# A change to a kernel

A Trainium2 kernel in Tile. Each change is traced through the code before it is run; then its result is given, and at the end why.

## The inputs

From the reference program:

~~~python
D_MODEL = 1024
BATCH = 1
SEQ = 2048
DEPTH = 2
GRID_W = 64
CTX_LEN = 256
N_MIXERS = 2
BLK = 128
WINDOW = 128
ROPE_BASE = 10000.0
EPS = 1e-6
NEG_INF = -1e30
A_HEADS = 16
A_KV_HEADS = 4
A_GROUP = A_HEADS // A_KV_HEADS
A_HEAD_DIM = 64
A_WIDTH = A_HEADS * A_HEAD_DIM
A_KV_WIDTH = A_KV_HEADS * A_HEAD_DIM
A_IN = A_WIDTH + 2 * A_KV_WIDTH + A_WIDTH
B_HEADS = 16
B_NOPE = 64
B_ROPE = 32
B_V = 64
B_Q_RANK = 256
B_KV_RANK = 128
B_WIDTH = B_HEADS * B_V
B_IN = B_Q_RANK + B_KV_RANK + B_ROPE + B_WIDTH
kernel_name = "hybrid_swa_sink_mla_dit_prefix"
_drawn_inputs = setup_inputs
def setup_inputs(seed: int = 0) -> dict:
    key = jax.random.key(seed)
    ks = jax.random.split(key, 24)
    f = jnp.float32
    D = D_MODEL
    def w(k, shape, fan_in):
        return jax.random.normal(k, shape, f) * fan_in ** -0.5
    def gain(k, n):
        return 1.0 + 0.02 * jax.random.normal(k, (n,), f)
    return {
        "x": jax.random.normal(ks[0], (BATCH, SEQ, D), f),
        "c": jax.random.normal(ks[1], (BATCH, D), f),
        "ctx": jax.random.normal(ks[2], (BATCH, CTX_LEN, D), f),
        "c_ctx": jax.random.normal(ks[3], (D,), f),
        "norm_g_0": gain(ks[4], D),
        "ada_w_0": w(ks[5], (D, 3 * D), D),
        "ada_b_0": 0.02 * jax.random.normal(ks[6], (3 * D,), f),
        "a_w_in_0": w(ks[7], (D, A_IN), D),
        "a_sinks_0": 0.5 * jax.random.normal(ks[8], (A_HEADS,), f),
        "a_w_o_0": w(ks[9], (A_WIDTH, D), A_WIDTH),
        "norm_g_1": gain(ks[10], D),
        "ada_w_1": w(ks[11], (D, 3 * D), D),
        "ada_b_1": 0.02 * jax.random.normal(ks[12], (3 * D,), f),
        "b_w_in_1": w(ks[13], (D, B_IN), D),
        "b_q_norm_1": gain(ks[14], B_Q_RANK),
        "b_w_uq_1": w(ks[15], (B_Q_RANK, B_HEADS * (B_NOPE + B_ROPE)), B_Q_RANK),
        "b_kv_norm_1": gain(ks[16], B_KV_RANK),
        "b_w_ukv_1": w(ks[17], (B_KV_RANK, B_HEADS * (B_NOPE + B_V)), B_KV_RANK),
        "b_w_o_1": w(ks[18], (B_WIDTH, D), B_WIDTH),
        "final_g": gain(ks[19], D),
    }
def setup_inputs(seed=0):
    import zlib
    import numpy as np
    out = dict(_drawn_inputs(seed))
    spreads = {}
    factors = {'norm_g_0': 8.0,
     'ada_b_0': 3.583,
     'a_sinks_0': 8.0,
     'norm_g_1': 8.0,
     'ada_b_1': 4.819,
     'b_q_norm_1': 8.0,
     'b_kv_norm_1': 8.0,
     'final_g': 2.824}
    for name, (base, spread) in spreads.items():
        noise = np.random.default_rng([zlib.crc32(name.encode()), seed]).standard_normal(out[name].shape)
        drawn = base * np.exp(spread * noise) if base else spread * noise
        out[name] = __import__('jax').numpy.asarray(drawn.astype(out[name].dtype))
    for name, factor in factors.items():
        out[name] = (out[name] * factor).astype(out[name].dtype)
    return out
~~~

## The kernel

This version passes the check below. Parts that the changes do not touch are left out, as marked.

~~~python
from contextlib import ExitStack
import concourse.bass as bass
import concourse.tile as tile
from concourse import mybir
from concourse.masks import make_identity
from concourse._compat import with_exitstack
F32 = mybir.dt.float32
F32R = mybir.dt.float32r
F16 = mybir.dt.float16
BF16 = mybir.dt.bfloat16
AF = mybir.ActivationFunctionType
ALU = mybir.AluOpType
AX = mybir.AxisListType
PSUM = bass.MemoryType.PSUM
DRAM = bass.MemoryType.DRAM
D = 1024
KT = 8
S = 2048
C = 256
T = S + C
NT = T // 128
# ... lines 22 to 24 left out
ET = mybir.EngineType
ORDERED = {ET.PE, ET.Activation, ET.DVE, ET.Pool}
@with_exitstack
def body(ctx: ExitStack, tc: tile.TileContext, x, c, ctxt, c_ctx, norm_g_0, ada_w_0, ada_b_0,
# ... lines 29 to 31 left out
    V, A, G, PE = nc.vector, nc.scalar, nc.gpsimd, nc.tensor
    def dma(out, in_, eng=None):
        f = [a.bitcast(F32) if a.dtype == F32R else a for a in (out, in_)]
        (eng or nc.sync).dma_start(out=f[0], in_=f[1])
    def mk(name, bufs=1, side="left", space=None):
        return tc.alloc_tile_pool(name=name, bufs=bufs, side=side, reuse_waits="tile",
                                  **({} if space is None else dict(space=space)))
# ... lines 39 to 41 left out
    const = ctx.enter_context(tc.tile_pool(name="const", bufs=1))
# ... lines 43 to 45 left out
    ident = const.tile([128, 128], F32, name="ident", tag="ident")
# ... lines 47 to 50 left out
    vinv = const.tile([128, 1], F32, name="vinv", tag="vinv")
    q2_d = [dtile(f"q2d{g}", [16, 128, 384], F32R) for g in range(NT // 3)]
    kk_d = dtile("kkd", [4, 128, 2, T], F32R)
    vv_d = [dtile(f"vvd{t}", [128, 256]) for t in range(NT)]
    ga_d = [dtile(f"gad{t}", [128, 8, 384]) for t in range(NT // 3)]
    x1_d = [dtile(f"x1d{t}", [128, D]) for t in range(NT)]
# ... lines 57 to 65 left out
        V.tensor_scalar(out=ms, in0=ss, scalar1=1.0 / n, scalar2=EPS, op0=ALU.mult, op1=ALU.add)
        r0 = pool.tile([128, 1], F32, name=name + "r", tag=name + "r")
        G.tensor_tensor(out=r0, in0=ms, in1=mhalf, op=ALU.pow)
        t = pool.tile([128, 1], F32, name=name + "t", tag=name + "t")
        V.tensor_tensor(out=t, in0=r0, in1=r0, op=ALU.mult)
        V.tensor_tensor(out=t, in0=t, in1=ms, op=ALU.mult)
        V.tensor_scalar(out=t, in0=t, scalar1=-0.5, scalar2=1.5, op0=ALU.mult, op1=ALU.add)
        V.tensor_tensor(out=t, in0=t, in1=r0, op=ALU.mult)
        return t
    def split_w(raw, h, l):
        G.tensor_scalar(out=h, in0=raw, scalar1=1.0, scalar2=0.0, op0=ALU.mult, op1=ALU.add)
        G.tensor_tensor(out=l, in0=raw, in1=h.bitcast(F32), op=ALU.subtract)
# ... lines 78 to 95 left out
        return pst_1.tile([128, 4, 128], F32, name="pt", tag="pt")
    def cond(pool):
        cs = pool.tile([16, 128], F32, name="cs", tag="cs", bufs=1)
        dma(out=cs[0:8], in_=c.rearrange("o (k p) -> (o k) p", p=128))
        dma(out=cs[8:16], in_=c_ctx.rearrange("(k p) -> k p", p=128))
        A.activation(out=cs, in_=cs, func=AF.Silu)
        p = bank()
        PE.transpose(out=p[:, 0, 0:16], in_=cs, identity=ident[0:16, 0:16])
        V.tensor_copy(out=silT, in_=p[:, 0, 0:16])
# ... lines 105 to 109 left out
        V.tensor_tensor(out=both[:, :, 2:4], in0=sil, in1=both[:, :, 0:2].bitcast(F32), op=ALU.subtract)
        V.tensor_copy(out=upper[:, :, 2:4], in_=zero.rearrange("p (k s) -> p k s", s=2))
# ... lines 112 to 119 left out
        dma(out=b[0:2].rearrange("p n c -> p (n c)"), in_=ada_b_0[0:2048].partition_broadcast(2), eng=A)
        dma(out=g.rearrange("p n c -> p (n c)"), in_=norm_g_0.partition_broadcast(4), eng=A)
# ... lines 122 to 140 left out
        V.tensor_tensor(out=row, in0=p[0:4, :], in1=row, op=ALU.add)
# ... lines 142 to 147 left out
        V.tensor_copy(out=cols, in_=p[:, :, 0:2])
        V.tensor_tensor(out=cols, in0=p[:, :, 2:4], in1=cols, op=ALU.add)
    ones = x_1.tile([128, 1], F32R, name="ones", tag="ones", bufs=1)
    V.tensor_scalar(out=ones, in0=ident[:, 0:1], scalar1=0.0, scalar2=1.0, op0=ALU.mult, op1=ALU.add)
    def ada1(layer, n):
        ada_w, ada_b, norm_g = ((ada_w_0, ada_b_0, norm_g_0), (ada_w_1, ada_b_1, norm_g_1))[layer]
        ns = slice(n * 512, (n + 1) * 512)
        hs = slice((n % 2) * 512, (n % 2 + 1) * 512)
        conds = range(2 if n < 4 or layer == 0 else 1)
        acc = [x_1.tile([128, 512], F32, name=f"adacc{s}", tag=f"adacc{s}", bufs=1) for s in conds]
# ... lines 158 to 167 left out
        dma(out=rows[:, 0, :], in_=ada_b[ns].unsqueeze(0))
# ... lines 169 to 186 left out
        V.tensor_reduce(out=m[:, 0:1], in_=vmx[:, 0], axis=AX.X, op=ALU.max)
        V.tensor_reduce(out=m[:, 1:2], in_=vmx[:, 1], axis=AX.X, op=ALU.min)
        V.tensor_scalar(out=m[:, 1:2], in0=m[:, 1:2], scalar1=-1.0, scalar2=None, op0=ALU.mult)
        V.tensor_tensor(out=m[:, 0:1], in0=m[:, 0:1], in1=m[:, 1:2], op=ALU.max)
        p = bank()
        PE.transpose(out=p[0:1, 0, :], in_=m[:, 0:1], identity=ident)
        r = small_1.tile([1, 128], F32, name="vr", tag="vr", bufs=1)
        V.reduce_max(out=r[:, 0:1], in_=p[0:1, 0, :], axis=AX.X)
        V.tensor_scalar(out=r[:, 0:1], in0=r[:, 0:1], scalar1=1e-30, scalar2=2.0 ** -14, op0=ALU.max, op1=ALU.mult)
        V.tensor_copy(out=r[:, 1:128], in_=r[:, 0:1].broadcast_to([1, 127]))
        p = bank()
        PE.transpose(out=p[:, 0, 0:1], in_=r, identity=ident[0:1, 0:1])
        V.tensor_copy(out=vinv, in_=p[:, 0, 0:1])
        V.reciprocal(out=vsc, in_=vinv)
    hts, tabs = {}, {}
    def modulated(g):
        xs = []
        def load(j):
            xt = work_1.tile([128, D], F32, name="xt", tag="xt", bufs=3)
# ... lines 206 to 217 left out
        def turned(k):
            if k == 0:
                hts[g] = [hp_1.tile([128, KT, 384], F32R, name=nm, tag=nm) for nm in ("hH", "hL")]
            hH, hL = hts[g]
            p = bank()
            for j in range(3):
                PE.transpose(out=p[:, j, :], in_=xs[j][:, k * 128:(k + 1) * 128], identity=ident)
            p = p.rearrange("p a b -> p (a b)")
            tmp = work_1.tile([128, 384], F32, name="tmp", tag="tmp")
            for s, lo, hi in ((1, 0, 256), (0, 256, 384)) if g == 0 else ((0, 0, 384),):
                ca, cb = [cols_0[:, i, k, s:s + 1] for i in (1, 0)]
                A.activation(out=hH[:, k, lo:hi], in_=p[:, lo:hi], func=AF.Identity, bias=cb, scale=ca)
                V.tensor_scalar(out=tmp[:, lo:hi], in0=p[:, lo:hi], scalar1=ca, scalar2=cb, op0=ALU.mult, op1=ALU.add)
            V.tensor_tensor(out=hL[:, k, :], in0=tmp, in1=hH[:, k, :].bitcast(F32), op=ALU.subtract)
        return ([lambda j=j: load(j) for j in range(3)] + [lambda j=j: norm(j) for j in range(3)]
                + [lambda k=k: turned(k) for k in range(KT)])
    COLS = (1024, 0, 512, 1536, 2048)
    ws = {}
    def weights(wi, ks, first=False):
        res = ws.setdefault(wi, {})
        for k in ks:
            raw = x_1.tile([128, 512], F32, name="wraw", tag="wraw", bufs=6)
            dma(out=raw, in_=a_w_in[k * 128:(k + 1) * 128, COLS[wi]:COLS[wi] + 512])
            H = wp_1.tile([128, 512], F32R, name="wH", tag="wH")
            L = wp_1.tile([128, 512], F32R, name="wL", tag="wL")
            if wi > 2:
                split_w(raw, H, L)
            elif first and k % 2 == 0:
                A.copy(out=H[:, 0:256].rearrange("p (w m e) -> p w m e", w=2, e=16),
                       in_=raw[:, 0:256].rearrange("p (m w e) -> p w m e", w=2, e=16))
                A.copy(out=H[:, 256:512], in_=raw[:, 256:512])
                V.tensor_tensor(out=L[:, 0:256].rearrange("p (w m e) -> p w m e", w=2, e=16),
                                in0=raw[:, 0:256].rearrange("p (m w e) -> p w m e", w=2, e=16),
                                in1=H[:, 0:256].rearrange("p (w m e) -> p w m e", w=2, e=16).bitcast(F32),
                                op=ALU.subtract)
                V.tensor_tensor(out=L[:, 256:512], in0=raw[:, 256:512], in1=H[:, 256:512].bitcast(F32),
                                op=ALU.subtract)
            else:
                for u in range(2):
                    us = slice(256 * u, 256 * u + 256)
                    if wi == 0 and u == 1:
                        split_w(raw[:, us], H[:, us], L[:, us])
                    else:
                        split_w(raw[:, us].rearrange("p (m w e) -> p w m e", w=2, e=16),
                                *[a[:, us].rearrange("p (w m e) -> p w m e", w=2, e=16) for a in (H, L)])
            res[k] = (H, L)
    def block(wi, g, c0):
        hH, hL = hts[g]
        wH, wL = [[ws[wi][k][i] for k in range(KT)] for i in range(2)]
        cs_ = slice(c0, c0 + 128)
# ... lines 268 to 273 left out
    def heads(wi, g, u):
        ps_ = []
        def fin():
            cs_, sn = [tabs[g][:, i, :] for i in range(2)]
            t = [work_1.tile([128, 2, 384], F32, name=f"rt{i}", tag=f"rt{i}") for i in range(2)]
            for w in range(2):
                V.tensor_tensor(out=t[0][:, w], in0=ps_[w], in1=cs_, op=ALU.mult)
                V.tensor_tensor(out=t[1][:, w], in0=ps_[1 - w], in1=sn, op=ALU.mult)
            for w, op in enumerate((ALU.subtract, ALU.add)):
                G.tensor_tensor(out=t[0][:, w], in0=t[0][:, w], in1=t[1][:, w], op=op)
            H = work_1.tile([128, 2, 384], F32R, name="qH", tag="qH")
            L = work_1.tile([128, 2, 384], F32R, name="qL", tag="qL")
            A.copy(out=H, in_=t[0])
            V.tensor_tensor(out=L, in0=t[0], in1=H.bitcast(F32), op=ALU.subtract)
# ... lines 288 to 296 left out
        def part(w):
            ps_.append(block(wi, g, 256 * u + 128 * w))
# ... lines 299 to 301 left out
    def values(g, j):
# ... lines 303 to 305 left out
        js = slice(j * 128, (j + 1) * 128)
# ... lines 307 to 312 left out
        A.copy(out=vv, in_=p)
        for i, op in enumerate((ALU.max, ALU.min)):
            V.tensor_reduce(out=vmx[:, i, t:t + 1], in_=p, axis=AX.X, op=op)
        dma(out=vv_d[t], in_=vv)
    def gate_part(wi, g, cb):
        p = block(wi, g, cb * 128)
        gs = x_1.tile([128, 384], F32, name="gs", tag="gs")
        A.activation(out=gs, in_=p, func=AF.Silu)
        dma(out=ga_d[g][:, (wi - 3) * 4 + cb, :], in_=gs)
    def project_in(wi, g):
        if wi == 0:
            return heads(0, g, 0) + [lambda j=j: values(g, j) for j in range(3)]
        if wi < 3:
            return heads(wi, g, 0) + heads(wi, g, 1)
        return [lambda cb=cb: gate_part(wi, g, cb) for cb in range(4)]
    def run(*lists):
        together(*[l for l in lists if l])
# ... lines 330 to 333 left out
    slots = []
# ... lines 335 to 350 left out
    for hf in range(2):
        g0 = 3 * hf
        for wi in range(5 - hf):
            for g in range(g0, g0 + 3):
# ... lines 355 to 357 left out
                if wi == 4 and g == g0 + 2:
                    side = modulated(g0 + 3)
                if g == g0 + 2:
                    weights((wi + 1) % 5, range(4))
                run(project_in(wi, g), side)
            weights((wi + 1) % 5, range(4, KT))
            if hf == 1 and wi == 0:
                value_scale()
            for ln in ADA[hf].get(wi, ()):
                ada1(*ln)
            if hf == 1 and wi == 2:
                rows_1 = small_1.tile([32, 128], F32, name="arows", tag="arows", bufs=1)
                for i in range(2):
                    dma(out=rows_1[16 * i:16 * i + 16], in_=ada_d[1][i, 0:2, :].rearrange("i (k p) -> (i k) p", p=128))
                p = bank()
                PE.transpose(out=p[:, 0, 0:32], in_=rows_1, identity=ident[0:32, 0:32])
                V.tensor_copy(out=cols_1.rearrange("p s i k -> p (s i k)"), in_=p[:, 0, 0:32])
    close(pst_1, small_1, work_1)
# ... lines 376 to 383 stand in the diff
    kws = [w0p_2.tile([128, 2, 384], F32R, name=f"kw{kv}", tag=f"kw{kv}") for kv in range(4)]
    sink = w0p_2.tile([128, 16], F32, name="sink", tag="sink")
# ... lines 386 to 405 stand in the diff
            wt.sort(key=lambda j: (j + 1) % 3)
        return dict(kv=kv, t=t, wt=wt, nw=len(wt) * 128, nk=len(wt) * 128 + 256)
    units = [unit(t, kv) for t in range(NT) for kv in range(4)]
    ogs, rest = {}, []
    def load_unit(u):
        kv, t, wt = u["kv"], u["t"], u["wt"]
        hs = slice(kv * 4, kv * 4 + 4)
        new = [] if not wt else wt if t in (NC_, NT - 1) else [t + 1]
        u["kw"] = kws[kv]
        for i, j in enumerate(new):
            o = (i if t == NT - 1 else (j + 1) % 3) * 128
# ... lines 417 to 521 stand in the diff
    def project(t):
        hold = {}
        ogH, ogL = ogs.pop(t)
        def part(nh, k):
            ns = slice(nh * 512, (nh + 1) * 512)
            if k == 0:
                hold["p"] = psy_2.tile([128, 512], F32, name="py", tag="py")
                if nh == 0:
                    if t in (0, NC_):
                        gates[0] = w1_2.tile([128, D], F32, name="gate", tag="gate")
                        dma(out=gates[0], in_=ada_d[0][1 if t == 0 else 0, 2].partition_broadcast(128))
                    hold["x"] = late_2.tile([128, D], F32, name="xt", tag="xt")
                    dma(out=hold["x"], in_=tok_src(t))
            p, xt = hold["p"], hold["x"]
            PE.matmul(p, ogH[:, k, :], woH[:, k, ns], start=(k == 0), stop=False)
            PE.matmul(p, ogH[:, k, :], woL[:, k, ns], start=False, stop=False)
            PE.matmul(p, ogL[:, k, :], woH[:, k, ns], start=False, stop=(k == KT - 1))
            if k < KT - 1:
                return
            y = late_2.tile([128, 512], F32, name="y", tag="y", bufs=1)
# ... lines 542 to 606 stand in the diff
    ckL = ckp.tile([128, T], F32R, name="ckL", tag="ckL")
    late_3 = mk("b1l")
    small_3 = mk("b1s", 2)
    work_3 = mk("b1k")
    w2_3 = mk("b1w2")
    wp_3 = mk("b1c")
    hp_3 = mk("b1h", 2)
    x2_3 = mk("b1x", 2)
    pst_3 = mk("b1pt", 3, space=PSUM)
    psm_3 = mk("b1pm", 3, space=PSUM)
    wH = w2_3.tile([128, KT, 416], F32R, name="wbH", tag="wbH")
    wL = w2_3.tile([128, KT, 416], F32R, name="wbL", tag="wbL")
    def split_in(raw, h, l, eng):
        A.copy(out=h, in_=raw)
        eng.tensor_tensor(out=l, in0=raw, in1=h.bitcast(F32), op=ALU.subtract)
    def gate_w(k):
        raw = raw_3[:, (k % 4) * 1024:(k % 4 + 1) * 1024]
        dma(out=raw, in_=b_w_in[k * 128:(k + 1) * 128, 416:1440])
        split_in(raw, wgH[:, k], wgL[:, k], G if k % 4 < 2 else V)
    def rope_k(dst, src, lt):
# ... lines 627 to 629 left out
        V.tensor_tensor(out=t1, in0=src, in1=csb[:, lt, :], op=ALU.mult)
        for w in range(2):
            V.tensor_tensor(out=v(t2)[:, :, w, :], in0=v(src)[:, :, 1 - w, :], in1=v(snb[:, lt, :])[:, :, w, :], op=ALU.mult)
        G.tensor_tensor(out=dst, in0=v(t1), in1=v(t2), op=ALU.add)
    grp = {}
    def fetch(t):
        xt = (x2_3 if t in (2, 3) else work_3).tile([128, D], F32, name="xt", tag="xt", bufs=2)
        dma(out=xt, in_=x1_d[t])
        grp["x", t] = xt
    def front(gi):
        st = {}
        def norm(j):
            t = 2 * gi + j
            ss = small_3.tile([128, 1], F32, name="ss", tag="ss")
            xt = st["x", j] = grp.pop(("x", t))
            junk = work_3.tile([128, D], BF16, name="junk", tag="junk")
            A.activation(out=junk, in_=xt, func=AF.Square, accum_out=ss)
            r = rstd(small_3, ss, D, "rs")
            A.activation(out=xt, in_=xt, func=AF.Copy, scale=r)
        def turned(u):
            if u == 0:
                if gi < NT // 2 - 1:
                    hb = hp_3.tile([128, 2, KT, 256], F32R, name="hb", tag="hb")
                else:
                    hb = pre_2.tile([128, 2, KT, 256], F32R, name="hb8", tag="pre")
                grp[gi] = [hb[:, 0], hb[:, 1]]
            hH, hL = grp[gi]
            p = pst_3.tile([128, 4, 128], F32, name="pt", tag="pt")
            for i in range(4):
                k = 2 * u + i // 2
                PE.transpose(out=p[:, i, :], in_=st["x", i % 2][:, k * 128:(k + 1) * 128], identity=ident)
            p = p.rearrange("p (k j) c -> p k (j c)", k=2)
            tmp = work_3.tile([128, 2, 256], F32, name="tmp", tag="tmp")
            s = 1 if gi == 0 else 0
            for i in range(2):
                k = 2 * u + i
                ca, cb = [cols_1[:, s, q, k:k + 1] for q in (1, 0)]
                A.activation(out=hH[:, k, :], in_=p[:, i], func=AF.Identity, bias=cb, scale=ca)
                V.tensor_scalar(out=tmp[:, i], in0=p[:, i], scalar1=ca, scalar2=cb, op0=ALU.mult, op1=ALU.add)
            us = slice(2 * u, 2 * u + 2)
            V.tensor_tensor(out=hL[:, us, :], in0=tmp, in1=hH[:, us, :].bitcast(F32), op=ALU.subtract)
            if u == 3 and 0 < gi < NT // 2 - 1:
                for j in range(2):
                    fetch(2 * gi + 2 + j)
        def proj(j, u):
            t = 2 * gi + j
            c0 = 0 if t >= NC_ else 256
            js = slice(j * 128, (j + 1) * 128)
# ... lines 678 to 688 left out
            for lo, hi in ((0, 256), (256, 384)):
# ... lines 690 to 693 left out
                A.activation(out=sq[:, 0:hi - lo], in_=p[:, lo:hi], func=AF.Square, accum_out=ssq)
                r = rstd(small_3, ssq, hi - lo, f"rq{lo}")
                V.scalar_tensor_tensor(out=cn[:, lo:hi], in0=p[:, lo:hi], scalar=r, in1=gqk[:, lo:hi],
                                       op0=ALU.mult, op1=ALU.mult)
# ... lines 698 to 702 left out
        def latents(j):
            t = 2 * gi + j
            ts = slice(t * 128, (t + 1) * 128)
            cn = st["cn", j]
            pc = pst_3.tile([128, 4, 128], F32, name="pt", tag="pt")
            if t >= NC_:
                for k in range(2):
                    PE.transpose(out=pc[:, k, :], in_=cn[:, k * 128:(k + 1) * 128], identity=ident)
            PE.transpose(out=pc[:, 2, :], in_=cn[:, 256:384], identity=ident)
            PE.transpose(out=pc[0:96, 3, :], in_=cn[:, 320:416], identity=ident)
            if t >= NC_:
# ... lines 714 to 716 left out
                A.copy(out=cqH, in_=pc[:, 0:2, :])
                V.tensor_tensor(out=cqL, in0=pc[:, 0:2, :], in1=cqH.bitcast(F32), op=ALU.subtract)
            A.copy(out=ckH[:, ts], in_=pc[:, 2, :])
            V.tensor_tensor(out=ckL[:, ts], in0=pc[:, 2, :], in1=ckH[:, ts].bitcast(F32), op=ALU.subtract)
            krs = late_3.tile([32, 2, 128], F32R, name="krs", tag="krs")
            A.copy(out=krs[:, 0, :], in_=pc[64:96, 3, :])
            V.tensor_tensor(out=krs[:, 1, :], in0=pc[64:96, 3, :], in1=krs[:, 0, :].bitcast(F32),
                            op=ALU.subtract)
            dma(out=krh_d[:, ts], in_=krs[:, 0, :])
            dma(out=krl_d[:, ts], in_=krs[:, 1, :])
        def query(p, c0):
            cqH, cqL = st["cq"]
            cs_ = slice(c0, c0 + 128)
# ... lines 730 to 733 left out
        def q_nope(b):
# ... lines 735 to 738 left out
            A.copy(out=st["qn"][:, b % 2, :], in_=p)
# ... lines 740 to 742 left out
        def q_rope(r):
# ... lines 744 to 750 left out
            V.tensor_tensor(out=t[0], in0=p, in1=st["tab"][:, 0:1, :].broadcast_to([128, 2, 256]), op=ALU.mult)
# ... lines 752 to 764 left out
    def gates_of(gi):
        hH, hL = grp[gi]
        st = {}
        def part(cb, u):
# ... lines 769 to 776 left out
            if u == 1:
                gs = wk_3.tile([128, 256], F32, name="gs", tag="gs", bufs=2)
# ... lines 779 to 785 left out
        dma(out=g2, in_=b_kv_norm.rearrange("(p o) -> p o", o=1))
        V.tensor_tensor(out=g2, in0=g2, in1=g2, op=ALU.mult)
        wv = work_3.tile([128, 16, 64], F32, name="wv", tag="xt", bufs=2)
        dma(out=wv, in_=b_w_ukv.rearrange("p (h w d) -> p h w d", w=2, d=64)[:, :, 1, :])
        wv = wv.rearrange("p h d -> p (h d)")
        A.activation(out=wv, in_=wv, func=AF.Square)
# ... lines 792 to 795 left out
        V.tensor_scalar(out=sc, in0=p[:, 0:8], scalar1=1e-30, scalar2=None, op0=ALU.max)
        G.tensor_tensor(out=sc, in0=sc, in1=mhalf.broadcast_to([128, 8]), op=ALU.pow)
        V.tensor_scalar(out=sc, in0=sc, scalar1=2.0 ** 14 / 128.0 ** 0.5, scalar2=None, op0=ALU.mult)
        dma(out=svb_d.rearrange("(j p) -> p j", p=128), in_=sc)
        r = small_3.tile([128, 8], F32, name="sr", tag="sr", bufs=1)
        V.reciprocal(out=r, in_=sc)
# ... lines 802 to 813 left out
    dma(out=csb, in_=cos_b.rearrange("(t p) d -> p t d", p=128))
    dma(out=snb, in_=sin_b.rearrange("(t p) d -> p t d", p=128))
    gqk = wp_3.tile([128, 384], F32, name="gqk", tag="gqk")
    dma(out=gqk[:, 0:256], in_=b_q_norm.partition_broadcast(128))
    dma(out=gqk[:, 256:384], in_=b_kv_norm.partition_broadcast(128))
    u_raw = raw_3[:, 0:3072].rearrange("p (k n) -> p k n", n=1536)
    for i in range(2):
        dma(out=u_raw[:, i], in_=b_w_uq[i * 128:(i + 1) * 128, :])
# ... lines 822 to 833 left out
    for i in range(2):
        raw = u_raw[:, i].rearrange("p (h d) -> p h d", d=96)
# ... lines 836 to 851 left out
    LAG = 4
# ... lines 853 to 860 left out
        dma(out=kT[i][0][64:96, :], in_=krh_d)
        dma(out=kT[i][1][64:96, :], in_=krl_d)
    wu = {}
    def wu_steps(j):
        st = {}
        def load():
            st["raw"] = wu_4.tile([128, 4, 2, 64], F32, name="wuraw", tag="wuraw", bufs=1)
# ... lines 868 to 871 left out
            G.tensor_tensor(out=st["raw"][:, :, 1, :], in0=st["raw"][:, :, 1, :], in1=st["sb"], op=ALU.mult)
# ... lines 873 to 896 left out
        dma(out=kT[1][i][0:64, ks], in_=stash[64 * i:64 * i + 64, ks], eng=A)
    vts = {}
    def gen_v(j, t, p):
# ... lines 900 to 904 left out
        vt = (vpB if j % 2 else vpA).tile([128, 4, 128], F16, name="vt", tag="vt")
# ... lines 906 to 913 left out
            p = pss_4.tile([128, 512], F32, name="pS", tag="pS") if i % 3 else rbank()
# ... lines 915 to 932 left out
    def score(u, i):
        h, b = u["h"], u["b"]
        qH, qL = qs_[h, b // 4][0:2]
        kH, kL = kT[h % 2]
        bs = slice((b % 4) * 128, (b % 4 + 1) * 128)
        if i == 0:
            u["s"] = sp_4.tile([128, T], F32, name="s", tag="s")
            u["mx"] = small_4.tile([128, 4], F32, name="mx", tag="mx")
        s, mx = u["s"], u["mx"]
        k0, kn = KCH[i]
        ks = slice(k0, k0 + kn)
        if i == 0:
            u["p"] = pss_4.tile([128, 1024], F32, name="pA", tag="pA", bufs=1)
        p = u["p"][:, i * 512:i * 512 + 512] if i < 2 else pss_4.tile([128, 512], F32, name="pS", tag="pS")[:, 0:kn]
        PE.matmul(p, qH[:, bs], kH[:, ks], start=True, stop=False)
        PE.matmul(p, qH[:, bs], kL[:, ks], start=False, stop=False)
        PE.matmul(p, qL[:, bs], kH[:, ks], start=False, stop=True)
        if i == 0:
            return
        if i == 1:
            p, ks = u["p"], slice(0, 1024)
        V.tensor_scalar(out=s[:, ks], in0=p, scalar1=1.0, scalar2=None, op0=ALU.mult, op1=ALU.max,
                        accum_out=mx[:, i - 1:i])
    def maximum(u):
        m = u["m"] = small_4.tile([128, 1], F32, name="m", tag="m")
        V.reduce_max(out=m, in_=u["mx"], axis=AX.X)
        V.tensor_scalar(out=m, in0=m, scalar1=-SC, scalar2=PS, op0=ALU.mult, op1=ALU.add)
    sums = {}
    def expo(u):
        s, b = u["s"], u["b"]
        if b % 4 == 0:
            sums[u["h"], b // 4] = small_4.tile([128, 4], F32, name="sm", tag="sm")
        sm = sums[u["h"], b // 4]
        A.activation(out=s, in_=s, func=AF.Exp, bias=u["m"], scale=SC, accum_out=sm[:, b % 4:b % 4 + 1])
    def halves(u):
        s = u["s"]
        u["pT"] = work_4.tile([128, 2, NT, 128], F16, name="pT", tag="pT", bufs=4)
        hl = work_4.tile([128, 2, T - NP0], F16, name="hl", tag="hl", bufs=2)
        A.copy(out=hl[:, 0], in_=s[:, NP0:T])
        nc.sync.dma_start_transpose(out=u["pT"][:, 0, NP:NT], in_=hl[:, 0])
        G.tensor_tensor(out=hl[:, 1], in0=s[:, NP0:T], in1=hl[:, 0], op=ALU.subtract)
        nc.sync.dma_start_transpose(out=u["pT"][:, 1, NP:NT], in_=hl[:, 1])
    def turn(u):
        u["pt"] = []
        for r in range(2):
            p = pst_4.tile([128, 3, 128], F32, name="pt", tag="pt")
            for i in range(3):
                k0 = (3 * r + i) * 128
                PE.transpose(out=p[:, i, :], in_=u["s"][:, k0:k0 + 128], identity=ident)
            u["pt"].append(p)
    def turned(u, w):
        for r in range(2):
            ph, pl = [u["pT"][:, i, 3 * r:3 * r + 3] for i in range(2)]
            if w == 0:
                A.copy(out=ph, in_=u["pt"][r])
            else:
                V.tensor_tensor(out=pl, in0=u["pt"][r], in1=ph, op=ALU.subtract)
    outs, gts = {}, {}
    def load_gate(h, ch):
        gt = gts[h, ch] = work_4.tile([128, 256], F32, name="gt", tag="gt", bufs=4)
        for w in range(2):
            dma(out=gt[64 * w:64 * w + 64, :], in_=gb_d[2 * ch + w][h % 2 * 64:h % 2 * 64 + 64, h // 2, :],
                eng=A)
    def value(u, t):
        h, b = u["h"], u["b"]
        if t == 0:
            u["acc"] = psv_4.tile([128, 2, 128], F32, name="pV", tag="pV")
        PE.matmul(u["acc"], vts[h // 4, t][:, h % 4, :], u["pT"][:, :, t], start=(t == 0), stop=(t == NT - 1))
        if h % 4 == 3 and b == 15 and h < 15:
            vts.pop((h // 4, t))
    def gather(u):
# ... lines 1004 to 1009 left out
        acc = u["acc"]
        V.tensor_reduce(out=x[:, b % 4], in_=acc.rearrange("p w q -> p q w"), axis=AX.X, op=ALU.add)
        if b % 4 == 3:
            sm = sums[h, b // 4]
# ... lines 1014 to 1020 left out
        A.copy(out=g["l"][64 * w:64 * w + 64], in_=g["x"][64 - 64 * w:128 - 64 * w, 2 * w:2 * w + 2])
    def join(u):
        h, b = u["h"], u["b"]
        if b % 2 == 0:
            return
        g = outs[h, b // 4]
        w = b % 4 // 2
        ws_ = slice(64 * w, 64 * w + 64)
        if w:
            rb = g["rb"] = work_4.tile([128, 2, 2, 64], F32, name="rb", tag="rb", bufs=1)
            rs = sums.pop((h, b // 4))
            G.tensor_copy(out=rb, in_=rs.rearrange("p (w x) -> p x w", w=2).unsqueeze(3).broadcast_to([128, 2, 2, 64]))
        G.tensor_tensor(out=g["o"][ws_], in0=g["x"][ws_, 2 * w:2 * w + 2], in1=g["l"][ws_], op=ALU.add)
    def norms(u):
        h, b = u["h"], u["b"]
        if b % 4 != 3:
            return
        g = outs[h, b // 4]
        gt = g["gt"] = gts.pop((h, b // 4))
        pR = rbank()
        for i in range(2):
            PE.transpose(out=pR[:, i * 128:(i + 1) * 128], in_=g["rb"][:, i].rearrange("p w d -> p (w d)"), identity=ident)
        V.scalar_tensor_tensor(out=gt, in0=pR[:, 0:256], scalar=inv[:, h:h + 1], in1=gt, op0=ALU.mult, op1=ALU.mult)
    def gated(u):
        h, b = u["h"], u["b"]
        if b % 4 != 3:
            return
        g = outs[h, b // 4]
        G.tensor_tensor(out=g["gt"], in0=g["o"].rearrange("p x q -> p (x q)"), in1=g["gt"], op=ALU.mult)
# ... lines 1050 to 1055 left out
        dma(out=ob_d[b // 4][r0:r0 + 64, h // 2, :].rearrange("d (w q) -> w d q", w=2), in_=g["gt"], eng=A)
# ... lines 1057 to 1069 left out
    wraw = {}
    def wo_load(q):
        wraw[q] = x_5.tile([128, 512], F32, name="woraw", tag="woraw")
        dma(out=wraw[q], in_=b_w_o[q // 2 * 128:q // 2 * 128 + 128, q % 2 * 512:q % 2 * 512 + 512])
    def wo_split(q, w):
        h, l = [t[:, q // 2, q % 2 * 512:q % 2 * 512 + 512] for t in (woH_5, woL_5)]
        if w == 0:
            A.copy(out=h, in_=wraw[q])
        else:
            G.tensor_tensor(out=l, in0=wraw.pop(q), in1=h.bitcast(F32), op=ALU.subtract)
    units = [dict(h=h, b=b) for h in range(16) for b in range(16)]
    nu = len(units)
# ... lines 1082 to 1088 left out
    def out_steps(lt, pool, extra):
# ... lines 1090 to 1102 left out
        def part(q, k):
# ... lines 1104 to 1126 left out
            for i in range(2 if len(cuts) > 3 else 1):
                hs = slice(i * 512, (i + 1) * 512) if len(cuts) > 3 else slice(0, D)
# ... lines 1129 to 1134 left out
    def step(n):
        us, ue, ut, uv = at(n), at(n - 1), at(n - 2), at(n - LAG)
        ug, uj, ud = at(n - LAG - 1), at(n - LAG - 2), at(n - LAG - 3)
# ... lines 1138 to 1177 left out
        for _ in range(min(4, len(tail))):
# ... lines 1179 to 1191 left out
        for _ in range(min(4, len(tail))):
# ... lines 1193 to 1215 left out
        for _ in range(min(4, len(tail))):
# ... lines 1217 to 1233 left out
    for nm, src in (("gate", ada_d[1][0, 2]), ("fg", final_g)):
        box[nm] = in_5.tile([128, D], F32, name=nm, tag=nm)
# ... lines 1236 to 1251 left out
def _constants():
# ... lines 1253 to 1264 left out
    for i, f in enumerate((np.cos, np.sin)):
        rot[:, i, C:] = np.tile(f(rows["a"]).astype(np.float32).T, (4, 1))
# ... lines 1267 to 1276 left out
def kernel(**inputs):
# ... lines 1278 to 1288 left out
    for name, a in arrays.items():
        args.append(nc.dram_tensor(name, a.shape, _mybir.dt.from_np(a.dtype), kind="ExternalInput").ap())
    args.append(nc.dram_tensor("out_0_dram", (1, S, D), F32, kind="ExternalOutput").ap())
# ... lines 1292 to 1295 left out
~~~

## The check

Each version is built for the chip and then run in the instruction-level simulator with its race detector on. The run must end, and the outputs must be finite and agree with the reference within bounds. A version can fail by a data race, a semaphore race, a deadlock, NaN or inf, wrong values, a read of memory that it has not written, or a refusal by the build. The simulator fills memory that was never written with NaN and refuses most reads of bytes that still belong to an earlier tile. Tile gives a tile its slot at its first write; tiles of one tag take their slots in the order in which the code first writes them, while other ready work may be reordered; a deadlock over slots is found when the kernel is built.

## Change 1, to the kernel above

~~~diff
--- before.py
+++ after.py
@@ -376,8 +376,7 @@
     late2_2 = mk("a2v", 2)
     w0p_2 = mk("a2c")
     small_2 = mk("a2s", 3)
-    work_2 = mk("a2k", 2)
-    pss_2 = mk("a2ps", 4, space=PSUM)
+    pss_2 = mk("a2ps", 2, space=PSUM)
     kc = w0p_2.tile([128, 4, 2, 256], F32R, name="kc", tag="kc")
     for kv in range(4):
         dma(out=kc[:, kv], in_=kk_d[kv, :, :, 0:C])
@@ -386,20 +385,23 @@
     dma(out=sink, in_=a_sinks.partition_broadcast(128))
     sink8 = w0p_2.tile([128, 16], F32, name="sink8", tag="sink8")
     V.tensor_scalar(out=sink8, in0=sink, scalar1=8.0, scalar2=None, op0=ALU.mult)
-    msk = w0p_2.tile([128, 640], F32, name="msk", tag="msk")
-    dma(out=msk, in_=mask)
-    vals = {}
+    msk = w0p_2.tile([128, 3, 640], F32, name="msk", tag="msk")
+    V.memset(msk[:, :, 0:C], 0.0)
+    for r in range(3):
+        dma(out=msk[:, r, C:640], in_=mask[:, 128 * r:128 * r + 384])
+    vals, raws = {}, {}
     def load_v(t):
-        raw = late2_2.tile([128, 4, 64], F32, name="vraw", tag="vraw", bufs=2)
-        dma(out=raw.rearrange("p h d -> p (h d)"), in_=vv_d[t])
+        raws[t] = late2_2.tile([128, 4, 64], F32, name="vraw", tag="vraw", bufs=3)
+        dma(out=raws[t].rearrange("p h d -> p (h d)"), in_=vv_d[t])
         if t < NC_:
-            dst = late2_2.tile([128, 4, 128], F16, name=f"vc{t}", tag=f"vc{t}", bufs=1)
+            vals[t] = late2_2.tile([128, 4, 128], F16, name=f"vc{t}", tag=f"vc{t}", bufs=1)
         else:
-            dst = late2_2.tile([128, 4, 128], F16, name="vt", tag="vt", bufs=6)
+            vals[t] = late2_2.tile([128, 4, 128], F16, name="vt", tag="vt", bufs=6)
+    def split_v(t):
+        raw, dst = raws.pop(t), vals[t]
         A.activation(out=dst[:, :, 0:64], in_=raw, func=AF.Copy, scale=vsc)
         V.scalar_tensor_tensor(out=dst[:, :, 64:128], in0=raw, scalar=vsc, in1=dst[:, :, 0:64],
                                op0=ALU.mult, op1=ALU.subtract)
-        vals[t] = dst
     def unit(t, kv):
         wt = [j for j in range(t - 1, t + 2) if t >= NC_ and NC_ <= j < NT]
         if t < NT - 1:
@@ -417,105 +419,111 @@
             dma(out=kws[kv][:, :, o:o + 128], in_=kk_d[kv, :, :, j * 128:(j + 1) * 128])
         u["q2"] = w0p_2.tile([128, 4, 128], F32R, name="q2", tag="q2", bufs=3)
         dma(out=u["q2"], in_=q2_d[t // 3][hs, :, (t % 3) * 128:(t % 3 + 1) * 128].rearrange("h p t -> p h t"), eng=A)
-        u["mx"] = small_2.tile([128, 4, 2], F32, name="mx", tag="mx")
-        u["s"] = [None] * 4
         for j in wt if kv == 0 else []:
             if j not in vals:
                 load_v(j)
     def load_gate(u):
         kv, t = u["kv"], u["t"]
-        u["gt"] = late2_2.tile([128, 2, 128], F32, name="gt", tag="gt", bufs=2)
+        u["gt"] = late2_2.tile([128, 2, 128], F32, name="gt", tag="gt", bufs=4)
         dma(out=u["gt"], in_=ga_d[t // 3][:, 2 * kv:2 * kv + 2, (t % 3) * 128:(t % 3 + 1) * 128])
+    def sinks(u):
+        hs = slice(u["kv"] * 4, u["kv"] * 4 + 4)
+        u["s"] = work_2.tile([128, 4, 641], F32, name="s4", tag="s4")
+        u["mx"] = small_2.tile([128, 4, 2], F32, name="mx", tag="mx")
+        for o in (u["s"][:, :, u["nk"]:u["nk"] + 1], u["mx"][:, :, 1:2]):
+            G.tensor_copy(out=o, in_=sink8[:, hs].unsqueeze(2))
     def score(u, g):
-        nw, nk, kv, wt = u["nw"], u["nk"], u["kv"], u["wt"]
-        q2, mx = u["q2"], u["mx"]
-        if g % 2 == 0:
-            u["sp", g // 2] = work_2.tile([128, 2, 640], F32, name="s4", tag="s4", bufs=5)
-        s = u["s"][g] = u["sp", g // 2][:, g % 2]
+        nw, nk, kv, wt, q2 = u["nw"], u["nk"], u["kv"], u["wt"], u["q2"]
+        p = pss_2.tile([128, 1024], F32, name="pS", tag="pS")
+        PE.matmul(p[:, C:512], q2[:, g, :], kc[:, kv, 0, :], start=True, stop=False)
+        PE.matmul(p[:, C:512], q2[:, g, :], kc[:, kv, 1, :], start=False, stop=True)
+        r = 0
         if nw:
             kw = u["kw"]
-            p = pss_2.tile([128, 512], F32, name="pS", tag="pS")
-            PE.matmul(p[:, 0:nw], q2[:, g, :], kw[:, 0, 0:nw], start=True, stop=False)
-            PE.matmul(p[:, 0:nw], q2[:, g, :], kw[:, 1, 0:nw], start=False, stop=True)
-            m0 = (wt[0] - u["t"] + 1) * 128
-            assert all((wt[i] - u["t"] + 1) % 3 == (m0 // 128 + i) % 3 for i in range(len(wt)))
-            V.tensor_tensor_reduce(out=s[:, 0:nw], in0=p[:, 0:nw], in1=msk[:, m0:m0 + nw], op0=ALU.add, op1=ALU.max,
-                                   scale=1.0, scalar=-3e38, accum_out=mx[:, g, 0:1])
-        if g % 2:
-            p = pss_2.tile([128, 2, 256], F32, name="pS", tag="pS")
-            for w in range(2):
-                gw = g - 1 + w
-                PE.matmul(p[:, w], q2[:, gw, :], kc[:, kv, 0, :], start=True, stop=False)
-                PE.matmul(p[:, w], q2[:, gw, :], kc[:, kv, 1, :], start=False, stop=True)
-            for w in range(2):
-                gw = g - 1 + w
-                V.tensor_scalar(out=u["sp", g // 2][:, w, nw:nk], in0=p[:, w], scalar1=1.0, scalar2=None,
-                                op0=ALU.mult, op1=ALU.max, accum_out=mx[:, gw, 1:2])
+            PE.matmul(p[:, 512:512 + nw], q2[:, g, :], kw[:, 0, 0:nw], start=True, stop=False)
+            PE.matmul(p[:, 512:512 + nw], q2[:, g, :], kw[:, 1, 0:nw], start=False, stop=True)
+            r = wt[0] - u["t"] + 1
+            assert all((wt[i] - u["t"] + 1) % 3 == (r + i) % 3 for i in range(len(wt)))
+        V.tensor_tensor_reduce(out=u["s"][:, g, 0:nk], in0=p[:, C:C + nk], in1=msk[:, r, 0:nk], op0=ALU.add, op1=ALU.max,
+                               scale=1.0, scalar=-3e38, accum_out=u["mx"][:, g, 0:1])
     def maxima(u):
-        hs = slice(u["kv"] * 4, u["kv"] * 4 + 4)
-        mx = u["mx"]
         u["nm"] = nm = small_2.tile([128, 4], F32, name="nm", tag="nm")
-        if u["nw"]:
-            V.tensor_tensor(out=nm, in0=mx[:, :, 0], in1=mx[:, :, 1], op=ALU.max)
-            V.tensor_tensor(out=nm, in0=nm, in1=sink8[:, hs], op=ALU.max)
-        else:
-            V.tensor_tensor(out=nm, in0=mx[:, :, 1], in1=sink8[:, hs], op=ALU.max)
+        V.tensor_reduce(out=nm, in_=u["mx"], axis=AX.X, op=ALU.max)
         V.tensor_scalar(out=nm, in0=nm, scalar1=-0.125, scalar2=PS, op0=ALU.mult, op1=ALU.add)
-        u["sm"] = small_2.tile([128, 4], F32, name="sm", tag="sm")
-        u["es"] = es_ = small_2.tile([128, 4], F32, name="es", tag="es")
-        V.tensor_tensor(out=es_, in0=sink[:, hs], in1=nm, op=ALU.add)
-    def expo(u, g):
-        nk, s = u["nk"], u["s"][g]
-        A.activation(out=s[:, 0:nk], in_=s[:, 0:nk], func=AF.Exp, bias=u["nm"][:, g:g + 1],
-                     scale=0.125, accum_out=u["sm"][:, g:g + 1])
-    def sums(u):
-        sm, es_ = u["sm"], u["es"]
-        A.activation(out=es_, in_=es_, func=AF.Exp)
-        V.tensor_tensor(out=sm, in0=sm, in1=es_, op=ALU.add)
-        V.reciprocal(out=sm, in_=sm)
+    def expo(u):
+        u["sm"] = small_2.tile([128, 4], F32, name="sm", tag="sm", bufs=4)
+        for g in range(4):
+            s = u["s"][:, g, 0:u["nk"] + 1]
+            A.activation(out=s, in_=s, func=AF.Exp, bias=u["nm"][:, g:g + 1], scale=0.125, accum_out=u["sm"][:, g:g + 1])
     def halves(u):
-        nh = u["nk"]
-        hl = mid_2.tile([128, 4 * 2 * 640], F16, name="hl", tag="hl")[:, 0:8 * nh]
-        h4 = hl.rearrange("p (g w k) -> p g w k", g=4, w=2)
-        for w in range(2):
-            gs = slice(2 * w, 2 * w + 2)
-            A.copy(out=h4[:, gs, 0], in_=u["sp", w][:, :, 0:nh])
-            G.tensor_tensor(out=h4[:, gs, 1], in0=u["sp", w][:, :, 0:nh], in1=h4[:, gs, 0], op=ALU.subtract)
-        n = nh // 128
-        ht = mid_2.tile([128, 4 * 2 * 5, 128], F16, name="ht", tag="ht")[:, 0:8 * n]
-        nc.sync.dma_start_transpose(out=ht, in_=hl)
-        u["ht"] = ht.rearrange("p (g w k) q -> p g w k q", g=4, w=2)
+        nw, s = u["nw"], u["s"]
+        if not nw:
+            return
+        i = units.index(u) % 2 * 3072
+        hl = hls[:, i:i + 8 * nw]
+        hd = mid_2.tile([128, 8 * 3, 128], F16, name="hd", tag="hd", bufs=3)[:, 0:8 * nw // 128]
+        u["hd"] = hd.rearrange("p (w g k) q -> p w g k q", w=2, g=4)
+        h4 = hl.rearrange("p (w g k) -> p w g k", w=2, g=4)
+        n = nw // 32
+        A.copy(out=h4[:, 0], in_=s[:, :, C:C + nw])
+        nc.sync.dma_start_transpose(out=hd[:, 0:n], in_=hl[:, 0:4 * nw])
+        G.tensor_tensor(out=h4[:, 1], in0=s[:, :, C:C + nw], in1=h4[:, 0], op=ALU.subtract)
+        nc.sync.dma_start_transpose(out=hd[:, n:2 * n], in_=hl[:, 4 * nw:8 * nw])
+    def turn(u):
+        u["hp"] = mid_2.tile([128, 2, 4, 2, 128], F16, name="hp", tag="hp")
+        u["pt"] = []
+        for r in range(2):
+            p = pst_2.tile([128, 2, 2, 128], F32, name="pT", tag="pT")
+            for g in range(2):
+                for k in range(2):
+                    PE.transpose(out=p[:, g, k], in_=u["s"][:, 2 * r + g, k * 128:(k + 1) * 128], identity=ident)
+            u["pt"].append(p)
+            A.copy(out=u["hp"][:, 0, 2 * r:2 * r + 2], in_=p)
+    def turned(u):
+        for r in range(2):
+            ph, pl = [u["hp"][:, w, 2 * r:2 * r + 2] for w in range(2)]
+            V.tensor_tensor(out=pl, in0=u["pt"][r], in1=ph, op=ALU.subtract)
     def value(u, i):
-        wt, kv, t = u["wt"], u["kv"], u["t"]
+        wt, kv = u["wt"], u["kv"]
         n = len(wt) + 2
+        if i >= n:
+            return
         if i == 0:
             u["acc"] = psv_2.tile([128, 512], F32, name="pV", tag="pV")
-        acc = u["acc"]
-        vs = vals[(wt + [0, 1])[i]][:, kv, :]
-        ph, pl = [u["ht"][:, :, w, i, :] for w in range(2)]
-        PE.matmul(acc, vs, ph, start=(i == 0), stop=False)
-        PE.matmul(acc, vs, pl, start=False, stop=(i == n - 1))
-        if i < n - 1:
-            return
-        pr_ = pst_2.tile([128, 4, 128], F32, name="pT", tag="pT")
+        vs = vals[([0, 1] + wt)[i]][:, kv, :]
+        for w in range(2):
+            PE.matmul(u["acc"], vs, u["hp"][:, w, :, i, :] if i < 2 else u["hd"][:, w, :, i - 2, :],
+                      start=(i == 0 and w == 0), stop=(i == n - 1 and w == 1))
+    def norms(u):
+        V.reciprocal(out=u["sm"], in_=u["sm"])
         rb = late2_2.tile([128, 4, 64], F32, name="rb", tag="rb", bufs=1)
-        V.tensor_copy(out=rb, in_=u["sm"].unsqueeze(2).broadcast_to([128, 4, 64]))
+        A.copy(out=rb, in_=u["sm"].unsqueeze(2).broadcast_to([128, 4, 64]))
+        u["rb"] = rb
+    def norms_2(u):
+        rb, gt = u["rb"], u["gt"]
+        pr_ = pst_2.tile([128, 2, 2, 128], F32, name="pT", tag="pT")
         for j in range(2):
-            PE.transpose(out=pr_[:, j, :], in_=rb[:, 2 * j:2 * j + 2, :].rearrange("p g d -> p (g d)"), identity=ident)
-        gt = u["gt"]
-        V.scalar_tensor_tensor(out=gt, in0=pr_[:, 0:2], scalar=vinv, in1=gt, op0=ALU.mult, op1=ALU.mult)
-        tl = late2_2.tile([64, 2, 2, 128], F32, name="tl", tag="tl", bufs=1)
-        V.tensor_copy(out=tl, in_=acc[64:128, :].rearrange("p (j w q) -> p j w q", w=2, q=128))
-        ah = acc[0:64, :].rearrange("p (j w q) -> p j w q", w=2, q=128)
-        o = late2_2.tile([128, 2, 128], F32, name="u", tag="u", bufs=1)
+            PE.transpose(out=pr_[:, 0, j, :], in_=rb[:, 2 * j:2 * j + 2, :].rearrange("p g d -> p (g d)"), identity=ident)
+        V.scalar_tensor_tensor(out=gt, in0=pr_[:, 0], scalar=vinv, in1=gt, op0=ALU.mult, op1=ALU.mult)
+    def lower(u):
+        u["tl"] = late2_2.tile([64, 2, 2, 128], F32, name="tl", tag="tl", bufs=1)
+        A.copy(out=u["tl"], in_=u["acc"][64:128, :].rearrange("p (j w q) -> p j w q", w=2, q=128))
+    def join(u):
+        ah = u["acc"][0:64, :].rearrange("p (j w q) -> p j w q", w=2, q=128)
+        u["o"] = late2_2.tile([128, 2, 128], F32, name="u", tag="u", bufs=2)
         for w in range(2):
-            V.tensor_tensor(out=o[64 * w:64 * w + 64], in0=ah[:, :, w, :], in1=tl[:, :, w, :], op=ALU.add)
-        G.tensor_tensor(out=o, in0=o, in1=gt, op=ALU.mult)
-        if kv == 0:
+            V.tensor_tensor(out=u["o"][64 * w:64 * w + 64], in0=ah[:, :, w, :], in1=u["tl"][:, :, w, :], op=ALU.add)
+    def gated(u):
+        G.tensor_tensor(out=u["o"], in0=u["o"], in1=u["gt"], op=ALU.mult)
+    def split_o(u, w):
+        kv, t = u["kv"], u["t"]
+        if kv == 0 and w == 0:
             ogs[t] = [late_2.tile([128, 8, 128], F32R, name=nm, tag=nm) for nm in ("ogH", "ogL")]
         ogH, ogL = [a[:, kv * 2:kv * 2 + 2, :] for a in ogs[t]]
-        A.copy(out=ogH, in_=o)
-        V.tensor_tensor(out=ogL, in0=o, in1=ogH.bitcast(F32), op=ALU.subtract)
+        if w == 0:
+            A.copy(out=ogH, in_=u["o"])
+            return
+        G.tensor_tensor(out=ogL, in0=u["o"], in1=ogH.bitcast(F32), op=ALU.subtract)
         if kv == 3:
             project(t)
     gates = {}
@@ -542,65 +550,116 @@
             V.tensor_tensor(out=y, in0=p, in1=gates[0][:, ns], op=ALU.mult)
             G.tensor_tensor(out=xt[:, ns], in0=y, in1=xt[:, ns], op=ALU.add)
             if nh == 1:
-                dma(out=x1_d[t], in_=xt)
+                stores.append(lambda: dma(out=x1_d[t], in_=xt))
         rest.extend(lambda nh=nh, k=k: part(nh, k) for nh in range(2) for k in range(KT))
-    def wo_part(k):
-        raw = late_2.tile([128, D], F32, name="woraw", tag="xt")
-        dma(out=raw, in_=a_w_o[k * 128:(k + 1) * 128, :])
+    stores, wos_ = [], {}
+    def wo_load(k):
+        wos_[k] = late_2.tile([128, D], F32, name="woraw", tag="xt")
+        dma(out=wos_[k], in_=a_w_o[k * 128:(k + 1) * 128, :])
+    def wo_split(k):
+        raw = wos_.pop(k)
         A.copy(out=woH[:, k], in_=raw)
         G.tensor_tensor(out=woL[:, k], in0=raw, in1=woH[:, k].bitcast(F32), op=ALU.subtract)
     nu = len(units)
-    NE = 2
-    def stage(n, i):
-        us = units[n] if n < nu else None
-        ue = units[n - 1] if 0 < n <= nu else None
-        ux = units[n - 2] if 1 < n <= nu + 1 else None
-        uv = units[n - 3] if n > 2 else None
-        if i == 0 and n + 1 < nu:
+    def at_0(n):
+        return units[n] if 0 <= n < nu else None
+    def stage(n):
+        us, ue, ut, uv = [at_0(n - d) for d in range(4)]
+        ua, ug, up = [at_0(n - d) for d in (4, 5, 6)]
+        def parts(m):
+            for _ in range(m if n > 8 else 0):
+                if rest:
+                    rest.pop(0)()
+        todo_, stores[:] = stores[:], []
+        if n + 1 < nu:
             load_unit(units[n + 1])
-        if i == 0 and 2 <= n < nu + 2:
-            load_gate(units[n - 2])
-        nv = len(uv["wt"]) + 2 if uv else 0
-        if ux and i == 0:
-            sums(ux)
-            halves(ux)
-        if us and i < 4:
-            score(us, i)
-        if ue and i < 4:
-            expo(ue, i)
-        if uv and 1 <= i <= nv:
-            value(uv, i - 1)
-        if us and i == 4:
+        if ue:
+            load_gate(ue)
+        for f in todo_:
+            f()
+        if n < KT:
+            wo_load(n)
+        if 0 < n <= KT:
+            wo_split(n - 1)
+        for j in [j for j, r in ready.items() if r <= n]:
+            ready.pop(j)
+            split_v(j)
+        for j in raws:
+            ready.setdefault(j, n + 2)
+        if us:
+            sinks(us)
+        if ug:
+            gated(ug)
+        if up:
+            split_o(up, 1)
+        if ua:
+            lower(ua)
+        if ue:
+            expo(ue)
+        if uv:
+            turned(uv)
+            norms(uv)
+        if us:
+            score(us, 0)
+        if ua:
+            join(ua)
+        parts(1)
+        if us:
+            score(us, 1)
+        if ue:
+            halves(ue)
+        if ut:
+            turn(ut)
+        parts(1)
+        if uv:
+            value(uv, 0)
+        if us:
+            score(us, 2)
+        if uv:
+            value(uv, 1)
+        parts(1)
+        if ug:
+            split_o(ug, 0)
+        if us:
+            score(us, 3)
             maxima(us)
-        if rest and 1 <= i <= 4 and (n > 6 or i < 3):
-            with tc.high_priority(offset=-200):
-                rest.pop(0)()
-        if uv and i == 5:
-            uv.clear()
+        if uv:
+            value(uv, 2)
+            norms_2(uv)
+        parts(1 if len(rest) < 24 else 2)
+        if uv:
+            value(uv, 3)
+            value(uv, 4)
+    ready = {}
     load_unit(units[0])
     load_v(0)
     load_v(1)
-    run([f for g in range(3, 6) for f in project_in(4, g)], [lambda n=n, i=i: stage(n, i) for n in range(NE) for i in range(6)])
+    for j in list(raws):
+        split_v(j)
+    run([f for g in range(3, 6) for f in project_in(4, g)])
     close(psm_1, hp_1, x_1, wp_1)
+    work_2 = mk("a2k", 3)
     mid_2 = mk("a2m", 2)
     pre_2 = mk("a2p", 1, "right")
     w1_2 = mk("a2w", 1, "right")
     late_2 = mk("a2l", 2, "right")
-    pst_2 = mk("a2pt", 1, space=PSUM)
-    psv_2 = mk("a2pv", 2, space=PSUM)
+    pst_2 = mk("a2pt", 2, space=PSUM)
+    psv_2 = mk("a2pv", 1, space=PSUM)
     psy_2 = mk("a2py", 1, "right", PSUM)
     woH = w1_2.tile([128, KT, D], F32R, name="woH", tag="woH")
     woL = w1_2.tile([128, KT, D], F32R, name="woL", tag="woL")
-    rest.extend(lambda k=k: wo_part(k) for k in range(KT))
-    for n in range(NE, nu + 3):
-        if n == nu - 8:
-            raw_3 = pre_2.tile([128, 4096], F32, name="wraw", tag="pre")
-            wb_raw = raw_3[:, 0:KT * 416].rearrange("p (k n) -> p k n", n=416)
-            for i in range(2):
-                dma(out=wb_raw[:, 4 * i:4 * i + 4],
-                    in_=b_w_in[i * 512:(i + 1) * 512, 0:416].rearrange("(k p) n -> p k n", p=128))
-        for i in range(6):
-            stage(n, i)
+    raw_3 = pre_2.tile([128, 4096], F32, name="wraw", tag="pre")
+    hls = raw_3.bitcast(F16)
+    with tc.manual_schedule(engines=ORDERED | {ET.SP}):
+        for n in range(nu + 7):
+            if n == nu + 2:
+                wb_raw = raw_3[:, 0:KT * 416].rearrange("p (k n) -> p k n", n=416)
+                for i in range(2):
+                    dma(out=wb_raw[:, 4 * i:4 * i + 4],
+                        in_=b_w_in[i * 512:(i + 1) * 512, 0:416].rearrange("(k p) n -> p k n", p=128))
+            stage(n)
+    for f in stores:
+        f()
     close(mid_2, work_2, small_2, w0p_2, late2_2, psv_2, pst_2, pss_2)
     ckp = mk("ckp")
     ckH = ckp.tile([128, T], F32R, name="ckH", tag="ckH")
~~~

### Trace

1. The hunks in order.
 - Pools: `work_2` moves later. `pss_2` drops from 4 to 2 bufs, with two-bank tiles.
 - Mask: `msk` becomes [128, 3, 640], with a memset part and three DMA parts.
 - Values: loading (`load_v`) is separated from `split_v`; `vraw` gets 3 bufs.
 - Units: `gt` gets 4 bufs. New `sinks` creates `s4` [128, 4, 641] and `mx`. `score` writes one 1024-column PSUM tile. `maxima` and `expo` are rewritten.
 - Transposes: `halves` keeps window keys on the DMA path, with `hls` and `hd`. `turn`/`turned` take the context keys through PE and tag `pT`.
 - Output: `norms`, `norms_2` (also tag `pT`), `lower`, `join`, `gated`, `split_o`.
 - Projection: the store becomes an entry of `stores`; `wo_part` becomes `wo_load`/`wo_split`.
 - `stage(n)` spans units n to n-6. The loop runs under `tc.manual_schedule(engines=ORDERED | {ET.SP})`. `work_2` has 3 bufs, `pst_2` 2, `psv_2` 1.

2. Mask and `score`. The memset covers columns 0:256 of all three rows and the DMAs cover 256:640. For r=2 the source is `mask[:, 256:640]`, inside the old 640 columns. The context scores land in p[:, 256:512], the end of one bank, and the window in p[:, 512:512+nw], the next bank, so no matmul exceeds a bank. The DVE read p[:, C:C+nk] with nk=640 covers 256:896, all written. With nw=0 it covers only 256:512. `r` is the old m0/128. Nothing unwritten is read.

3. `sinks` and the sums. The write at column nk of `s` is a [128, 4, 1] copy on Pool, SBUF to SBUF, which is legal. `sink8` is 8·sink, and `expo` applies scale 0.125, so the extra column becomes exp(sink + bias). It adds to `accum_out` just as the removed `es` did. `mx[:, :, 0]` comes from the scores and `mx[:, :, 1]` from the sinks, so both are written before the reduce. Sound.

4. Space. PSUM in the main phase: `pss_2` is 2 × 4 KiB, or 4 banks. `pst_2` is 2 × [2,2,128] fp32, or 2 banks. `psv_2` is 1 and `psy_2` is 1. The total is 8, exactly full, so `pT` really has two slots. In SBUF, `mid_2` goes from 40960 to 3·6144 + 2·4096 = 26624 bytes. `work_2` goes from 25600 to 30816. `msk` adds 5120, `gt` 2048 and `vraw` 1024. The net is slightly lower, leaving aside the small tiles.

5. Slots of `s4`. Unit n's tile is written in stage n, and its last read is `turn` in stage n+2. Stage n+3 takes the slot again, and three bufs suffice. `sm` (4 bufs) lives from stage n+1 to stage n+3. `q2` (3 bufs) also closes.

6. Slots of `gt`. Stage m loads the gate of unit m-1 at its start, while unit m-5 is still to be read by `gated(ug)` later in the stage. That makes five tiles for four slots. Does this lock? The SP DMA waits for Pool's `gated`. At m=5, Pool's earlier work is `wo_split(4)`, whose raw was loaded in stage 4, and `sinks` of unit 5, whose slot was freed in stage 4. `gated` needs `join` of the previous stage. None of these needs the SP DMA of stage 5, so taken alone the wait is late but acyclic.

7. `pV`, `tl`, `u`. The single `pV` slot is read by `lower` and `join`, which stand before `value(uv, 0)` of the same stage. `tl` is written and read in one stage. For `u` with 2 bufs, `split_o(up, 1)` precedes `join(ua)` in the stage, so unit m-6's tile is released before unit m-4's is written. These close.

8. Slots of `pT`. The writers are `turn`, with `for r in range(2): p = pst_2.tile(... tag="pT")`, and `norms_2`, with `pr_ = pst_2.tile(... tag="pT")`. That is three tiles per stage. The reads of `turn`'s tiles are `A.copy(... in_=p)` in `turn` and `V.tensor_tensor(out=pl, in0=u["pt"][r], ...)` in `turned`. `stage` calls `turn(ut)` for unit n-2 and `turned(uv)` for unit n-3, so the second read comes one stage later.
 - Stage 2: ut is unit 0. `turn` takes slots A and B; uv is None.
 - Stage 3: `turned(unit 0)` on DVE reads and frees A and B. `turn(unit 1)` takes both again. Then `norms_2(unit 0)` asks for a third tile while both are held by unit 1, whose last read is `turned(unit 1)` in stage 4.
 
 Can the DVE reach that read? The DVE order in stage 3 after `turned(unit 0)` includes `V.scalar_tensor_tensor(out=gt, in0=pr_[:, 0], ...)` in `norms_2`. It reads `pr_`, so it needs the PE transposes into it. Those need a slot, and a slot needs `turned(unit 1)`, which stands later on the same DVE. `ORDERED` holds `ET.PE` and `ET.DVE`, and the loop is under `tc.manual_schedule(engines=ORDERED | {ET.SP})`. The code order is therefore held, and the later subtraction cannot move forward.
 
 The cycle is: `pr_` transposes → release of a `pT` slot → `turned(unit 1)` → DVE order → `stt` of `norms_2(unit 0)` → `pr_` transposes.

9. Does some other line free a slot? `turn`'s `A.copy` is only one of the two readers, so the ACT read does not release the tile. `pst_2` is made with `mk("a2pt", 2, space=PSUM)`, and step 4 leaves no spare bank. The tile has no `bufs` override. Units 0 and 1 both pass through `turn` and `norms_2` whatever `nw` is, because neither function tests it. The cycle stands, and a middle stage such as n=40 would show the same.

10. `halves`. `hls` has 8192 fp16 elements; the highest use is 3072 + 3072 = 6144. Both transposes are issued from SP, so there is one transposing stream here. `hd` with nw=384 has 24 blocks of 128, matching its shape. The half for unit n is reused by unit n+2, which Tile orders through the tile accesses.

11. End of the loop. `project(17)` runs at n = 71 + 6 = 77 of the last index 78, adding 16 entries to `rest`. Two stages pop about 4 each, so some remain. Their final part appends to `stores`, but `for f in stores: f()` runs directly after the loop. Where `rest` is drained afterwards is in lines left out, so whether the store of `x1_d[17]` is lost cannot be settled. It would in any case show only in a run.

12. Weighing. The three-tiles-over-two-slots cycle on `pT` at stage 3 holds for every order the manual schedule permits, and a deadlock over slots is found while the kernel is built. The possible lost store comes later and is unproved. The forecast is a deadlock, reported by the build at the first `norms_2`.

Verdict before the run: it deadlocks (chance of passing: 4 in 100).

### Result

The version deadlocked.

~~~text
DeadlockException: Deadlock detected!
Tile gt_6366 (needed by I-6367, InstDMACopy from kernel.py::35) is waiting for a slot of tag 'gt' (without tag= or offset=, a tile's tag is its name) of pool 'a2v' (bufs=4); all of that tag's slots are held by gt_6150, gt_6186, gt_6235, gt_6298.
Tile pT_6292 (needed by I-6293, InstMatmult from kernel.py::506) is waiting for a slot of tag 'pT' (without tag= or offset=, a tile's tag is its name) of pool 'a2pt' (bufs=2); all of that tag's slots are held by pT_6264, pT_6270.
If the tiles on a line above must be live at the same time, raise bufs= for their tag or give some of them another tag.
  line 1351, in kernel: with _tile.TileContext(nc, schedule_with_timeline_sim=True) as tc:
~~~

## Trying a fix

Step 8 found it: pT_6264 and pT_6270 are `turn`'s two tiles, pT_6292 is `norms_2`'s; gt_6366 merely waits behind them. Calling `norms_2` before `turn` needs no bank. Step 11's open store also needs mending: unprinted lines cannot flush the new `stores`, so t=17 must store directly.

~~~diff
--- before.py
+++ after.py
@@ -551,5 +551,8 @@
             G.tensor_tensor(out=xt[:, ns], in0=y, in1=xt[:, ns], op=ALU.add)
             if nh == 1:
-                stores.append(lambda: dma(out=x1_d[t], in_=xt))
+                if t < NT - 1:
+                    stores.append(lambda: dma(out=x1_d[t], in_=xt))
+                else:
+                    dma(out=x1_d[t], in_=xt)
         rest.extend(lambda nh=nh, k=k: part(nh, k) for nh in range(2) for k in range(KT))
     stores, wos_ = [], {}
@@ -607,4 +610,6 @@
         if us:
             score(us, 1)
+        if uv:
+            norms_2(uv)
         if ue:
             halves(ue)
@@ -626,5 +631,4 @@
         if uv:
             value(uv, 2)
-            norms_2(uv)
         parts(1 if len(rest) < 24 else 2)
         if uv:
~~~

`turned(uv)` frees both `pT` slots, `norms_2(uv)` borrows one and its DVE read frees it, then `turn(ut)` takes both. `rb` and `gt` are ready by then, and no bank is added. The gate wait resolves through `gated`. The last projection stores whenever its final part runs, likely in unprinted lines. The remaining risk is another slot cycle, which the deadlock could hide. Chance of passing: 77 in 100.

The patched version passed the check.

The pass confirms the patched version as a whole (it was not run on a chip), and that `gt` with four bufs needed no change. The patch cures the fault; it gives up `turn` taking both its slots before `norms_2` has released its tile. The store hunk was not run alone and guesses that unprinted lines drain `rest`. "must store directly" is too strong: draining `rest` before `for f in stores: f()` is another place to mend.

## Why change 1 failed

A helper that borrows a slot for a moment needs one that is free, or whose release does not wait for the helper itself, as it does when the releasing read stands behind the helper's own read on the same engine. This follows from the two bufs of `pst_2` and the engine order that `ORDERED` keeps. Before the change `value` alone asked for `pT`, one tile per unit, and read it at once.

The store has its own rule: work deferred into a list has to be queued before the list's last flush. `project(17)` queues 16 entries at n=77 and stages 77 and 78 take four each, so eight remain, the final part among them. Before the change that part issued the DMA itself, whenever it ran.

On a chip. The build stops while the instructions are being ordered, so no program exists and nothing reaches a chip.

The trace in hindsight. Step 8 decided it, and step 9 rightly found no other line that frees a slot. Step 6 also holds: the patched version passed with `gt` and `load_gate(ue)` unchanged.

Step 4 is false where it says "The net is slightly lower". It leaves out the second buffer of `u`, 1024 bytes. The listed changes give -14336 + 5216 + 5120 + 2048 + 1024 + 1024 = +96 bytes before small tiles.

Step 11 is false where it says that the loss "cannot be settled". `stores` is new with the change, so no left-out line flushes it, and the final part of `project(17)` is still in `rest` when the printed flush runs. Wherever `rest` is drained later, that store of `x1_d[17]` is only appended. This is read from the code; no run had the store fault alone.

To carry over. When a software pipeline under a fixed engine order shares one tag between helpers, count the tiles live at each request. Check that the read which frees the slot does not wait, by the order of its engine or through other engines, for an instruction that needs the new tile. When work is deferred into a list, check that the last entry is queued before the last flush.
